# A change to a kernel

A Trainium2 kernel in raw Bass. Each change is traced through the code before it is run; then its result is given, and at the end why.

## The inputs

From the reference program:

~~~python
D_MODEL = 1024
BATCH = 1
SEQ = 512
DEPTH = 1
MIX_WIDTH = D_MODEL // 2
DN_HEADS = 4
DN_DIM = MIX_WIDTH // DN_HEADS
DN_CONV = 5
CHUNK = 64
POOL_WINDOWS = (2, 4, 8, 16)
POOL_GROUPS = 4
POOL_DIM = MIX_WIDTH // POOL_GROUPS
ML_HEADS = 4
ML_V_DIM = MIX_WIDTH // ML_HEADS
ML_QK_DIM = ML_V_DIM // 2
N_BRANCH = 3
N_EXPERTS = 32
N_GROUPS = 8
EXPERTS_PER_GROUP = N_EXPERTS // N_GROUPS
TOP_K = 2
D_EXPERT = D_MODEL // 2
MOE_BLOCK = 128
LN_EPS = 1e-5
NORM_EPS = 1e-6
SPLITS = (3 * MIX_WIDTH,
          MIX_WIDTH,
          2 * DN_HEADS,
          2 * DN_HEADS,
          MIX_WIDTH,
          ML_HEADS * ML_QK_DIM,
          ML_HEADS * ML_QK_DIM,
          MIX_WIDTH,
          MIX_WIDTH,
          2 * ML_HEADS,
          2 * ML_HEADS,
          N_BRANCH * D_MODEL)
D_IN_PROJ = sum(SPLITS)
kernel_name = 'hybrid_gdn_pool_mlstm_grouped_moe_encoder'
~~~

The reference program's inputs, by name, type and shape:

~~~text
x: float32 [1, 512, 1024]
ln_in_g: float32 [1024]
ln_in_b: float32 [1024]
w_in: float32 [1, 1024, 7200]
dn_conv_w: float32 [1, 5, 1536]
dn_a_log: float32 [1, 8]
dn_dt_bias: float32 [1, 8]
dn_norm_w: float32 [1, 512]
pool_w: float32 [1, 4, 128, 128]
pool_scale: float32 [1, 512]
ml_gate_b: float32 [1, 16]
ml_norm_w: float32 [1, 512]
w_branch: float32 [1, 3, 512, 1024]
w_out: float32 [1, 1024, 1024]
ln_mix_g: float32 [1, 1024]
ln_mix_b: float32 [1, 1024]
router_w: float32 [1024, 32]
router_b: float32 [32]
moe_w1: float32 [1, 32, 1024, 512]
moe_w3: float32 [1, 32, 1024, 512]
moe_w2: float32 [1, 32, 512, 1024]
ln_ffn_g: float32 [1, 1024]
ln_ffn_b: float32 [1, 1024]
~~~

## The kernel

This version passes the check below. Parts that the changes do not touch are left out, as marked.

~~~python
import concourse.bass as bass
from concourse import mybir
from concourse.alu_op_type import AluOpType as ALU
from contextlib import ExitStack
import numpy as np
F32 = mybir.dt.float32
F32R = mybir.dt.float32r
I32 = mybir.dt.int32
ACT = mybir.ActivationFunctionType
AX = mybir.AxisListType
P = 128
SEQ, DM = 512, 1024
NT = SEQ // P
KT = DM // P
# ... lines 15 to 25 left out
WC = KT * FE
HALF = WC // 2
NRAW, NSPLIT = 12, 3
# ... lines 29 to 39 left out
    upto, after = (j <= i), (j >= i)
# ... lines 41 to 57 left out
        half = win // 2
# ... lines 59 to 69 left out
PRODUCTS = ((0, 0), (0, 1), (1, 0))
class Chain:
    def __init__(self, eng, sem):
        self.eng, self.sem, self.n, self.base = eng, sem, 0, 0
# ... lines 74 to 89 left out
def hybrid_encoder(nc, x, ln_in_g, ln_in_b, w_in, pool_w, w_branch, w_out, ln_mix_g, ln_mix_b,
                   moe_w1, moe_w3, moe_w2, ln_ffn_g, ln_ffn_b, const, small, out):
    root = ExitStack()
    stages = [[]]
    def sem(name):
        stages[-1].append(nc.alloc_semaphore(name))
        return stages[-1][-1]
# ... lines 97 to 114 left out
    with root:
        def sb(stack, name, shape, dt=F32, side=None):
            return stack.enter_context(nc.sbuf_tensor(name, shape, dt, side=side))
# ... lines 118 to 127 left out
        mixer = ExitStack()
        yT = sb(mixer, "yT", [P, 3, NH, SEQ])
        inputs = ExitStack()
        h_part = [sb(inputs, f"h_part{i}", [P, KT, SEQ], F32R) for i in range(2)]
        attention = ExitStack()
        qkT = sb(attention, "qkT", [P, 2, NH, SEQ])
        kTok = sb(attention, "kTok", [P, NT, NH, DV])
        vTok = sb(attention, "vTok", [P, NT, NH, DV])
        beta = sb(attention, "beta", [P, NT, 8])
        cum = sb(attention, "cum", [P, NT, 24])
        gg = sb(attention, "gg", [P, NT, 24])
        mstack = ExitStack()
        mk = sb(mstack, "mk", [P, 2, SEQ])
        mq = sb(mstack, "mq", [P, NH, SEQ])
        mvx = sb(mstack, "mvx", [P, NT, NH, DV + 1])
        mrow = sb(mstack, "mrow", [P, 2, SEQ])
        acol = sb(mstack, "acol", [P, NT, 8])
        emx = sb(mstack, "emx", [P, NT, 8])
        rooms = h2[:, :, :].rearrange("p a b -> p (a b)")
        gw = [rooms[:, KT * P * i:KT * P * (i + 1)].rearrange("p (k n) -> p k n", k=KT) for i in range(2)]
        bw = [rooms[:, 2 * KT * P + NH * P * i:2 * KT * P + NH * P * (i + 1)].rearrange("p (k n) -> p k n", k=NH) for i in range(2)]
        w_rows = w_in.rearrange("(p k) n -> p k n", k=KT)
        front(nc, sem, sb, pb, cn, locals())
        next_stage()
        mlstm(nc, sem, sb, pb, cn, locals())
        next_stage()
        mstack.close()
        deltanet(nc, sem, sb, pb, cn, locals())
# ... lines 156 to 161 stand in the diff
                   norm_ready, gmul_ready, g, ln_in, lag):
    for step in range(NT + lag):
        t = step
        if t < NT:
            x_ready(t)
            for half in range(2):
                chain.add(dve.bn_stats(stats[:, t, half, :], src[:, t, 512 * half:512 * half + 512]))
            chain.wait()
            dve.bn_aggr(mv[:, t, :], stats[:, t, :, :]).then_inc(stats_ready, 1)
            dve.wait_ge(std_ready, t + 1)
            chain.link(dve.reciprocal(rstd[:, t:t + 1], rstd[:, t:t + 1]))
            dve.wait_ge(stats_ready, t + 1)
            dve.tensor_scalar(nmr[:, t:t + 1], mv[:, t, 0:1], rstd[:, t:t + 1], -1.0, ALU.mult, ALU.mult).then_inc(scale_ready, 1)
        t = step - lag
        if t >= 0:
            if t == 0:
                dve.wait_ge(ln_in, 32)
            dve.wait_ge(norm_ready, t + 1)
            dve.tensor_tensor(src[:, t, :], src[:, t, :], g, ALU.mult).then_inc(gmul_ready, 1)
def layer_norm_act(act, src, mv, rstd, nmr, eps, stats_ready, std_ready, scale_ready, norm_ready, between=None):
    for t in range(NT):
        if between is not None:
            between(t)
        act.wait_ge(stats_ready, t + 1)
        act.activation(rstd[:, t:t + 1], mv[:, t, 1:2], ACT.Sqrt, bias=eps).then_inc(std_ready, 1)
        act.wait_ge(scale_ready, t + 1)
        act.activation(src[:, t, :], src[:, t, :], ACT.Identity, scale=rstd[:, t:t + 1],
                       bias=nmr[:, t:t + 1]).then_inc(norm_ready, 1)
def front(nc, sem, sb, pb, cn, v):
# ... lines 191 to 196 left out
    st = ExitStack()
    with st:
# ... lines 199 to 211 left out
        sp = sb(st, "sp", [P, 3, NT, 16])
# ... lines 213 to 261 left out
        with nc.Block() as block:
# ... lines 263 to 284 left out
            def _(pe):
# ... lines 286 to 295 left out
                def chunk(c, between=None):
# ... lines 297 to 299 left out
                    for m in range(2):
                        if n >= 3:
                            pe.wait_ge(proj_copied, n - 2)
                        if C_MV <= starts[c] < C_MV + MW:
                            for half in range(2):
                                t = 2 * m + half
                                for k in range(KT):
                                    for a, b in PRODUCTS:
# ... lines 308 to 310 left out
                        else:
                            for k in range(KT):
                                for a, b in PRODUCTS:
# ... lines 314 to 324 left out
                for k in range(KT):
                    for a, b in PRODUCTS:
# ... lines 327 to 340 left out
                for d, tri in enumerate((cn("upto"), cn("after"))):
                    a, b = slice(4 * d, 4 * d + 4), slice(8 + 4 * d, 12 + 4 * d)
# ... lines 343 to 390 left out
            def _(act):
                act.wait_ge(eps_set, 1)
                def copy_turned(t):
                    for half in range(2):
                        act.wait_ge(turned, 2 * t + half + 1)
                        act.activation(h_part[0][:, 4 * half:4 * half + 4, t * P:(t + 1) * P],
                                       gate_banks[2 * t + half][:, :].rearrange("p (k s) -> p k s", k=4), ACT.Copy).then_inc(turn_copied, 1)
                def high(c):
# ... lines 399 to 403 left out
                    act.activation(w_part[c % 2][0], raw_room(c), ACT.Copy).then_inc(w_high, 1)
# ... lines 405 to 413 left out
                act.activation(ws_part[0], sml[:, SM_W:SM_W + KT * 32].rearrange("p (k n) -> p k n", k=KT), ACT.Copy).then_inc(ws_high, 1)
                def token_gates():
                    act.wait_ge(small_proj, 1)
                    act.activation(ab[:, :, :], gps[:, 0:128].rearrange("p (t n) -> p t n", t=NT), ACT.Copy).then_inc(small_copied, 1)
# ... lines 418 to 426 left out
                def gates(n):
                    if n == 4:
                        act.wait_ge(rows_proj, 1)
                        act.activation(nrm[0:32, 0, :], rps[0][0:32, :], ACT.Copy).then_inc(rows_copied, 1)
# ... lines 431 to 433 left out
                def copy_qkv(n):
# ... lines 435 to 437 left out
                    act.activation(raw[:, n % 3, 2:2 + SEQ], pj[n % 3][:, :], ACT.Copy).then_inc(proj_copied, 1)
# ... lines 439 to 453 left out
                for n in range(12, 16):
                    ahead(n)
                    act.wait_ge(proj_done, n + 1)
                    if n < 14:
                        act.wait_ge(rows_zero, 2)
                        for half in range(2):
                            rows = slice(QK * half, QK * half + QK)
                            last = act.activation(mq[rows, 2 * (n - 12) + half, :], pj[n % 3][rows, :], ACT.Copy)
                    else:
                        last = act.activation(mk[:, n - 14, :], pj[n % 3][:, :], ACT.Copy, scale=QK ** -0.5)
# ... lines 464 to 475 left out
                def token_copy(m):
                    act.wait_ge(tok_turned, m + 1)
                    dst = (kTok if m < 4 else vTok)[:, m % 4, :, :]
                    act.activation(dst, tp[m % 2][:, :].rearrange("p (h e) -> p h e", h=NH), ACT.Copy).then_inc(tok_copied, 1)
                square(0)
                for n in range(16, 20):
# ... lines 482 to 485 left out
                    for half in range(2):
                        last = act.activation(mvx[:, tiles + half, heads:heads + 2, 0:DV], src[:, half], ACT.Copy)
# ... lines 488 to 490 left out
                for n in range(20, 24):
# ... lines 492 to 495 left out
                    act.activation(up[:, 8:8 + SEQ], pj[n % 3][:, :], ACT.Copy).then_inc(proj_copied, 1)
# ... lines 497 to 507 left out
                for n in range(28, 32):
# ... lines 509 to 513 left out
                    act.activation(yT[:, 1, g, :], rps[g % 2][:, :], ACT.Copy,
                                   scale=sml[:, SM_NORM + 4 + g:SM_NORM + 5 + g]).then_inc(pool_done, 1)
            @block.vector
            def _(dve):
# ... lines 518 to 529 left out
                def low(c):
# ... lines 531 to 533 left out
                    dve.tensor_tensor(w_part[c % 2][1], raw_room(c), w_part[c % 2][0].bitcast(F32), ALU.subtract).then_inc(w_low_dve, 1)
                for n in range(2 * NT):
# ... lines 536 to 538 left out
                    at = (slice(None), slice(4 * half, 4 * half + 4), slice(t * P, (t + 1) * P))
                    dve.wait_ge(turn_copied, n + 1)
                    dve.tensor_tensor(h_part[1][at], gate_banks[n][:, :].rearrange("p (k s) -> p k s", k=4),
                                      h_part[0][at].bitcast(F32), ALU.subtract).then_inc(turn_low, 1)
                low(1)
                dve.wait_ge(ws_high, 1)
                dve.tensor_tensor(ws_part[1], sml[:, SM_W:SM_W + KT * 32].rearrange("p (k n) -> p k n", k=KT),
                                  ws_part[0].bitcast(F32), ALU.subtract).then_inc(ws_low, 1)
                def gates():
# ... lines 548 to 564 left out
                    dve.tensor_tensor(gg[:, :, 8:16], sp[:, 2, :, 8:16], sp[:, 1, :, 8:16], ALU.subtract).then_inc(gates_done, 1)
# ... lines 566 to 568 left out
                    for t in range(1, NT):
                        u = NT - 1 - t
                        first = dve.tensor_tensor(others[:, t, 0:4], others[:, t - 1, 0:4], gg[:, t - 1, 8:12], ALU.add)
                        second = dve.tensor_tensor(others[:, u, 4:8], others[:, u + 1, 4:8], gg[:, u + 1, 12:16], ALU.add)
                        if t < NT - 1:
                            chain.add(first)
                            chain.link(second)
                        else:
                            first.then_inc(gates_done, 1)
                            second.then_inc(gates_done, 1)
# ... lines 579 to 597 left out
                dve.tensor_tensor(acol[:, :, :], gg[:, :, 16:24], cum[:, :, 16:24], ALU.subtract).then_inc(a_done, 1)
# ... lines 599 to 622 left out
            def _(pool):
# ... lines 624 to 633 left out
                for c in POOL_LOW:
                    pool.wait_ge(proj_done, 2 * (c - 1))
                    pool.wait_ge(w_high, c + 1)
                    pool.tensor_tensor(w_part[c % 2][1], raw_room(c), w_part[c % 2][0].bitcast(F32), ALU.subtract).then_inc(w_low_pool, 1)
# ... lines 638 to 640 left out
                for g in range(4):
# ... lines 642 to 655 left out
                    pool.tensor_tensor(yT[:, 1, g, :], w, up[:, 8:8 + SEQ], ALU.subtract).then_inc(pooled, 1)
                    pool.wait_ge(pooled, g + 1)
def mlstm(nc, sem, sb, pb, cn, v):
    sml, epsc, yT, mq, mvx, mrow, acol, emx = (v[k] for k in ("sml", "epsc", "yT", "mq", "mvx", "mrow", "acol", "emx"))
    ident = v["ident"]
    st = ExitStack()
    with st:
# ... lines 663 to 680 left out
        with nc.Block() as block:
# ... lines 682 to 736 left out
            def _(act):
                def copy_scores(h):
                    if h >= 2:
                        act.wait_ge(weighted, 2 * (h - 1))
                    for j in range(NT):
                        n = 4 * h + j
                        act.wait_ge(score_done, n + 1)
                        act.activation(scores[:, h % 2, j, :], qb[n % 2][:, :], ACT.Copy).then_inc(score_copied, 1)
# ... lines 745 to 779 left out
            def _(dve):
# ... lines 781 to 828 left out
                def norm(h):
                    for t in range(NT):
                        g = h * NT + t
                        o = hs[:, t, h, :]
                        dve.tensor_scalar(o, o, mv[:, g, 0:1], rstd[:, g:g + 1], ALU.subtract, ALU.mult).then_inc(mnormed, 1)
# ... lines 834 to 846 left out
def deltanet(nc, sem, sb, pb, cn, v):
# ... lines 848 to 850 left out
    st = ExitStack()
    NB = 2 * NT
    BATCH = [(m % 2, m // 2 if m % 2 == 0 else NT - 1 - m // 2) for m in range(NB)]
    with st:
# ... lines 855 to 930 left out
        def tile(t):
            return slice(t * P, (t + 1) * P)
        def heads(ap):
            return ap[:, :].rearrange("p (h e) -> p h e", h=NH)
        def halves(ap, l, side):
            return ap.rearrange("p h (n s b) -> p h n s b", s=2, b=LEVELS[l])[:, :, :, side, :]
# ... lines 937 to 942 left out
        with nc.Block() as block:
# ... lines 944 to 981 left out
            def _(pe):
                pe.wait_ge(s_zero, 2)
                for op in order:
                    if op[0] == "fill":
                        what, c, r, k = op[1:]
                        if what == "gate":
# ... lines 988 to 992 left out
                            for a, b in PRODUCTS:
# ... lines 994 to 1104 left out
            def _(act):
                act.wait_ge(eg_arg, 1)
                act.activation(eg[:, :, :, :], eg[:, :, :, :], ACT.Exp).then_inc(eg_ready, 1)
                def high(g):
# ... lines 1109 to 1113 left out
                    act.activation(gw_part[g % 2][0], gw[g % 2], ACT.Copy).then_inc(gw_high, 1)
                high(0)
                high(1)
                for op in order:
# ... lines 1118 to 1144 left out
                    elif kind == "turn":
                        act.wait_ge(turn_done, m + 1)
                        act.activation(tn[:, m % 4, :, :], heads(pr[1]), ACT.Copy).then_inc(tn_copied, 1)
                    elif kind == "again":
                        l = op[2]
                        act.wait_ge(again_done, at_again(m, l) + 1)
                        act.activation(halves(tn[:, m % 4, :, :], l, d), halves(heads(lv[d]), l, d), ACT.Copy).then_inc(again_copied, 1)
                    elif kind == "y1":
                        act.wait_ge(y1_done, at_level(m, op[2]) + 1)
                        act.wait_ge(y1_cleared, at_level(m, op[2]) + 1)
                        act.activation(halves(y1s[:, d, :, :], op[2], d), packed(lv[d], 0, op[2]),
                                       ACT.Copy).then_inc(y1_copied, 1)
                    elif kind == "write" and m < NB // 2:
                        act.wait_ge(o_done, m + 1)
                        act.activation(oT[:, :, tile(t)], heads(sc[m % 2]), ACT.Copy).then_inc(o_taken, 1)
# ... lines 1160 to 1171 left out
            def _(dve):
# ... lines 1173 to 1176 left out
                chain.add(dve.tensor_tensor(eg[:, :, 1, :], cum[:, :, 8:16], cum[:, :, 0:8], ALU.subtract))
                chain.wait()
                dve.tensor_copy(eg[:, :, 2, :], cum[:, :, 8:16]).then_inc(eg_arg, 1)
                def low(g):
# ... lines 1181 to 1185 left out
                    dve.tensor_tensor(gw_part[g % 2][1], gw[g % 2], gw_part[g % 2][0].bitcast(F32), ALU.subtract).then_inc(gw_low, 1)
                low(0)
                low(1)
                for op in order:
# ... lines 1190 to 1210 left out
                    col = slice(4 * d, 4 * d + 4)
                    if kind == "gram":
# ... lines 1213 to 1216 left out
                        chain.link(dve.tensor_tensor(dd, heads(pr[0]), bc(cum[:, t, col], 2, P), ALU.subtract))
# ... lines 1218 to 1235 left out
                    elif kind == "p2":
# ... lines 1237 to 1239 left out
                        dve.tensor_tensor(old, old, packed(lv[d], 1, l), ALU.subtract).then_inc(t_updated, 1)
                    elif kind == "read":
# ... lines 1242 to 1245 left out
                        dve.tensor_tensor(r, vTok[:, t, :, :], r, ALU.subtract).then_inc(r_ready, 1)
# ... lines 1247 to 1289 left out
                        pool.tensor_tensor(ot[:, i % 2, :, :], mt[:, m % 4, :, :], bc(cn(f"level{d}_{LEVELS[l]}"), 1, NH),
                                           ALU.mult).then_inc(ot_ready, 1)
def weight_units(count):
    units = []
    for e in range(count + 1):
        if e < count:
            units += [("w1", e, 0), ("w1", e, 1), ("w3", e, 0), ("w3", e, 1)]
        if e >= 1:
            units += [("w2", e - 1, 0), ("w2", e - 1, 1)]
    return units
def carve(room, *sizes):
    views, at = [], 0
    for n in sizes:
        views.append(room[:, at:at + n])
        at += n
    return views
def back(nc, sem, sb, pb, cn, v):
    w_in, w_branch, w_out = v["w_in"], v["w_branch"], v["w_out"]
    cst, sml, epsc, yT, h2 = (v[k] for k in ("cst", "sml", "epsc", "yT", "h2"))
    ident, ones = v["ident"], v["ones"]
    raw = v["wraw"]
    dram = {name: v["moe_" + name].rearrange("e (p k) n -> e p (k n)", p=P) for name in ("w1", "w3", "w2")}
    FT = FE // P
    TE = NT * NE
    st = ExitStack()
    with st:
        with ExitStack() as first:
            hT = sb(first, "h2T", [P, KT, SEQ])
            small_a = sb(first, "small_a", [P, HALF])
# ... lines 1319 to 1324 stand in the diff
        xg = sb(st, "xg", [SLOTS, 2, DM])
        xs = sb(st, "xs", [P, 2, KT, 2, SLOTS], F32R)
        hc = sb(st, "hc", [P, 2, FE])
        s1, sl, s3, act_t = (sb(st, n, [P, FT, SLOTS]) for n in ("s1", "sl", "s3", "act_t"))
        ys = sb(st, "ys", [SLOTS, 2, DM])
        rows_all = sb(st, "rows_all", [SLOTS, 2, NE + OVER], I32)
        flag = sb(st, "flag", [1, 1 + OVER], I32)
        gate_tok = sb(st, "gate_tok", [P, 2, NT])
        stats, mv, rstd = sb(st, "stats2", [P, NT, 2, 6]), sb(st, "mv2", [P, NT, 2]), sb(st, "rstd2", [P, NT])
        onek = sb(st, "onek", [P, 2, NT, NE])
        wo = raw[:, 8:12, :].rearrange("p (r a) (b n) -> p r (a b) n", r=2, n=512)
        merged = raw[:, 6:8, :].rearrange("p a (b n) -> p (a b) n", n=SEQ)
        free_at = COFF["upto"][0]
        lng, lnb = cst[:, free_at:free_at + DM], cst[:, free_at + DM:free_at + 2 * DM]
        sco, posk, sk = carve(cst[:, free_at + 2 * DM:], TE, 2 * NT, 4 * NT)
        sco, sk = sco.rearrange("p (t e) -> p t e", t=NT), sk.rearrange("p (a t) -> p a t", a=4)
        gf, bf, scratch = lng, lnb, cst[:, free_at:free_at + 2 * DM]
        sel, rank, mask, earlier, m23, table, place_one = carve(
            small_a, TE, TE, TE, 5 * NE, NE, 2 * NT * 2 * NE, 2 * NT * SLOTS)
        gw_col, bw_col = carve(place_one, KT * NE, KT * NE)
        lgt, pk, hi, lo, g3, gm, gts, sums, gcol, bcol, bias = carve(
            small_b, TE, 2 * TE, 2 * NT * NG, 2 * NT * NG, 3 * NT * NG, 2 * NT, 6 * NT * NG, 2 * NE, KT, KT, NE)
        tok = lambda ap: ap.rearrange("p (t e) -> p t e", t=NT)
        sel, rank, mask, lgt = tok(sel), tok(rank), tok(mask), tok(lgt)
        earlier = earlier.rearrange("p (t e) -> p t e", t=NT + 1)
        table = table.rearrange("p (i c e) -> p i c e", c=2, e=NE)
        place_one = place_one.rearrange("p (i s) -> p i s", s=SLOTS)
        pk = pk.rearrange("p (i e) -> p i e", e=NE)
        hi, lo = (r.rearrange("p (g a) -> p g a", a=2) for r in (hi, lo))
# ... lines 1354 to 1375 left out
        cp = pb(st, "cp")
        yp, gp, lp = [hb[0], hb[1], yb[0]], gb, tx
        AT_ROWS = TE + NE
        AT_SPARE = AT_ROWS + 2 * NE
        AT_SUMS = AT_SPARE + 2 * OVER
        class Count:
            def __init__(self, sem, base=0):
                self.sem, self.base = sem, base
        class Signals:
            def __init__(self, first=None):
                units = len(weight_units(NE))
                self.by_name = {}
                def put(name, total):
                    self.by_name[name] = Count(sem("moe_" + name)) if first is None else Count(first.by_name[name].sem, total)
                    return self.by_name[name]
                self.w_in = [put(f"w_in{i}", 16 * (units // NRAW)) for i in range(NRAW)]
                self.gathered = [put(f"gathered{i}", 8 * NE) for i in range(2)]
                self.scattered = [put(f"scattered{i}", 8 * NE) for i in range(2)]
                self.hi_done, self.lo_done, self.split_used = (put(n, 4 * NE) for n in ("hi_done", "lo_done", "split_used"))
                self.w2_used, self.y_ready = put("w2_used", 2 * NE), put("y_ready", 2 * NE)
                (self.x_turned, self.xhi_done, self.xlo_done, self.h1_copied, self.h3_copied, self.h1_turned, self.h3_turned,
                 self.h1_summed, self.h3_summed, self.silu_done, self.act_done) = (put(n, NE) for n in (
                     "x_turned", "xhi_done", "xlo_done", "h1_copied", "h3_copied", "h1_turned", "h3_turned",
                     "h1_summed", "h3_summed", "silu_done", "act_done"))
        assert len(weight_units(NE)) % NRAW == 0
        S = Signals()
        S2 = Signals(S)
        kept_in, wo_in, h_in = [sem(f"kept_in{i}") for i in range(KT // 2)], [sem(f"wo_in{i}") for i in range(2)], [sem(f"h_in{i}") for i in range(NT)]
# ... lines 1404 to 1409 stand in the diff
            sem(n) for n in ("mg_turned", "mg_turn_copied", "mg_logits", "mg_logit_set", "mg_scores"))
        mask_done, earlier_done, pos_done = sem("mg_mask"), sem("mg_earlier"), sem("mg_pos")
        table_done, place_done, rows_summed, rows_done = (sem("mg_" + n) for n in ("table", "place", "rows_summed", "rows"))
        spare_done, spare_summed, over_ready = sem("mg_spare"), sem("mg_spare_summed"), sem("mg_over_ready")
        zeroed = sem("moe_zeroed")
        y_in = [sem(f"y_in{t}") for t in range(NT)]
        lnf_in, out_stored = sem("ln3_in"), sem("out_done")
        fstats_ready, fstd_ready, o_ready = (sem(f"ln3_{n}") for n in ("stats", "std", "o"))
        dve_chain = sem("back_dve_chain")
        def wait(eng, count, value):
            if value > 0:
                eng.wait_ge(count.sem, count.base + value)
        def place_of(units, which, e, half):
            q = units.index((which, e, half))
            return q % NRAW, 16 * (q // NRAW + 1)
        def split_unit(e, which, half):
            return 4 * e + (0 if which == "w1" else 2) + half
        def first_weights(sp, places):
            for q in places:
                which, e, half = weight_units(NE)[q]
                sp.dma_start(raw[:, q, :], dram[which][e][:, half * HALF:(half + 1) * HALF]).then_inc(S.w_in[q].sem, 16)
        def sync_program(sp, S, count, expert, begun, between=None):
            units = weight_units(count)
            for q, (which, e, half) in enumerate(units):
                if q < begun:
                    continue
                if q >= NRAW:
                    before, eb, hb_ = units[q - NRAW]
# ... lines 1438 to 1441 left out
                sp.dma_start(raw[:, q % NRAW, :], expert(sp, dram[which], e)[:, half * HALF:(half + 1) * HALF])\
# ... lines 1443 to 1466 left out
        def tensor_program(pe, S, count, between=None):
# ... lines 1468 to 1474 left out
            def first_products(e, which, half):
# ... lines 1476 to 1484 left out
                for kk in range(4):
                    lhs = xs[:, e % 2, 4 * half + kk, :, :].rearrange("p a s -> p (a s)")
                    cols = slice(kk * FE, (kk + 1) * FE)
                    pe.matmul(bank[:, :], lhs, whi[:, u % NSPLIT, cols], start=(half == 0 and kk == 0), stop=False)
                    last = pe.matmul(bank[:, :], lhs, wlo[:, u % NSPLIT, cols], start=False, stop=(half == 1 and kk == 3))
# ... lines 1490 to 1502 left out
            def second_products(e, half):
# ... lines 1504 to 1508 left out
                for kk in range(2):
                    k = 2 * half + kk
                    for c in range(2):
                        cols = slice(kk * DM + c * 512, kk * DM + c * 512 + 512)
# ... lines 1513 to 1533 left out
        def scalar_program(act, S, count):
            units = weight_units(count)
            def high(u):
# ... lines 1537 to 1540 left out
                wait(act, S.split_used, u + 1 - NSPLIT)
                act.activation(whi[:, u % NSPLIT, :], raw[:, room, :], ACT.Copy).then_inc(S.hi_done.sem, 1)
            def x_high(e):
                wait(act, S.x_turned, e + 1)
                wait(act, S.split_used, 4 * (e - 1))
                act.activation(xs[:, e % 2, :, 0, :], tx[:, :].rearrange("p (k s) -> p k s", k=KT), ACT.Copy).then_inc(S.xhi_done.sem, 1)
            def copy_h1(e):
                wait(act, S.split_used, 4 * e + 2)
                wait(act, S.h1_turned, e)
                act.activation(hc[:, 0, :], hb[0][:, :], ACT.Copy).then_inc(S.h1_copied.sem, 1)
            def copy_h3(e):
                wait(act, S.split_used, 4 * e + 4)
                wait(act, S.h3_turned, e)
                act.activation(hc[:, 1, :], hb[1][:, :], ACT.Copy).then_inc(S.h3_copied.sem, 1)
# ... lines 1555 to 1558 left out
            def take_y(e):
                wait(act, S.w2_used, 2 * e + 2)
                wait(act, S.scattered[e % 2], 16 * (e // 2))
                for c in range(2):
                    act.activation(ys[:, e % 2, c * 512:c * 512 + 512], yb[c][0:SLOTS, :], ACT.Copy).then_inc(S.y_ready.sem, 1)
# ... lines 1564 to 1581 left out
        def vector_program(dve, S, count, begun=0, between=None):
            units = weight_units(count)
            def low(u):
# ... lines 1585 to 1588 left out
                dve.tensor_tensor(wlo[:, u % NSPLIT, :], raw[:, room, :], whi[:, u % NSPLIT, :].bitcast(F32), ALU.subtract).then_inc(S.lo_done.sem, 1)
            def x_low(e):
                wait(dve, S.xhi_done, e + 1)
                dve.tensor_tensor(xs[:, e % 2, :, 1, :], tx[:, :].rearrange("p (k s) -> p k s", k=KT),
                                  xs[:, e % 2, :, 0, :].bitcast(F32), ALU.subtract).then_inc(S.xlo_done.sem, 1)
# ... lines 1594 to 1607 left out
            x_low(0)
            for e in range(count + 1):
                if e >= 1:
                    product(e - 1)
                low(4 * e + 2)
                low(4 * e + 3)
                low(4 * e + 4)
                if e + 1 < count:
                    x_low(e + 1)
                if e < count:
                    sum_h1(e)
                low(4 * e + 5)
                if between is not None:
                    between(e)
        def blocks_left(eng):
            eng.wait_ge(over_ready, 1)
            return eng.value_load(flag[0:1, 0:1], min_val=0, max_val=OVER)
        def further(eng, w, e):
            ex = eng.value_load(flag[0:1, e + 1:e + 2], min_val=0, max_val=NE - 1)
            return w[bass.ds(ex, 1)].rearrange("o p n -> (o p) n")
        with nc.Block() as block:
            @block.sync
            def _(sp):
                for row, col in ((v["ln_mix_g"], gcol), (v["ln_mix_b"], bcol)):
                    sp.dma_start(col, row.rearrange("o (p k) -> (o p) k", k=KT)).then_inc(col_in, 16)
                for c in range(KT):
                    sp.dma_start(sig[:, c, :], v["kept_dram"][0, c]).then_inc(kept_in[c // 2], 16)
                    sp.dma_start(merged[:, c, :], v["kept_dram"][1, c]).then_inc(kept_in[c // 2], 16)
                for half in range(2):
# ... lines 1637 to 1650 stand in the diff
                def between(q):
                    if q == 6 * 8:
                        sp.wait_ge(over_ready, 1)
                        sp.dma_start(gf, v["ln_ffn_g"].to_broadcast([P, DM])).then_inc(lnf_in, 16)
                        sp.dma_start(bf, v["ln_ffn_b"].to_broadcast([P, DM])).then_inc(lnf_in, 16)
                sync_program(sp, S, NE, lambda eng, w, e: w[e], NRAW, between)
                left = blocks_left(sp)
                all_scattered(sp, S, NE)
                with sp.If(left > 0):
                    sync_program(sp, S2, OVER, further, 0)
                    all_scattered(sp, S2, OVER)
                for t in range(NT):
                    sp.dma_start(yr[:, t, :, :], v["y_dram"].rearrange("(s q) d -> s q d", q=2)[t * P:(t + 1) * P, :, :]).then_inc(y_in[t], 16)
                for t in range(NT):
                    sp.wait_ge(o_ready, t + 1)
                    sp.dma_start(v["out"][t * P:(t + 1) * P, :], h2[:, t, :]).then_inc(out_stored, 16)
                sp.wait_ge(out_stored, 16 * NT)
            @block.tensor
            def _(pe):
                for c in range(KT):
                    if c >= 3:
                        pe.wait_ge(part_done, c - 2)
                    for k in range(NH):
                        last = pe.matmul(yp[c % 3][:, :], h2[:, k, c * P:(c + 1) * P], yT[:, 0, k, :],
                                         start=(k == 0), stop=(k == NH - 1))
# ... lines 1676 to 1691 stand in the diff
                    pe.wait_ge(res_done, 2 * t + 2)
                    for half in range(2):
                        if t >= 1:
                            pe.wait_ge(turn_copied, 2 * t + half - 1)
                        for k in range(4):
                            last = pe.transpose(gp[half][:, k * P:(k + 1) * P], h2[:, t, 4 * half + k::KT], ident)
                        last.then_inc(turned, 1)
                def logits(t):
                    if t == NT - 1:
                        pe.wait_ge(logit_set, t)
                    for k in range(KT):
                        if k % 4 == 0:
                            pe.wait_ge(turn_copied, 2 * t + k // 4 + 1)
                        last = pe.matmul(lp[:, t * NE:(t + 1) * NE], hT[:, k, t * P:(t + 1) * P], wc[:, k, :],
                                         start=(k == 0), stop=(k == KT - 1))
                    last.then_inc(logit_done, 1)
                for t in range(NT):
                    project(t, 0)
                    if t >= 1:
                        turn(t - 1)
                    if t == 2:
                        pe.wait_ge(router_set, 1)
                    if t >= 2:
                        logits(t - 2)
                    if t < NT - 1:
                        project(t, 1)
                    else:
                        project(t, 1, range(4))
                        logits(t - 1)
                        project(t, 1, range(4, KT))
                turn(NT - 1)
                logits(NT - 1)
                pe.wait_ge(mask_done, 1)
                pe.matmul(cp[:, 0:TE], cn("before"), mask.rearrange("p t e -> p (t e)"), start=True, stop=False)
                pe.wait_ge(earlier_done, 4)
                pe.matmul(cp[:, 0:TE], ones, earlier[:, 0:NT, :].rearrange("p t e -> p (t e)"), start=False, stop=True)
                pe.matmul(cp[:, TE:TE + NE], ones, earlier[:, NT, :], start=True, stop=True).then_inc(pos_done, 1)
                pe.wait_ge(table_done, 1)
                for i in range(2 * NT):
                    if i % NT == 0:
                        pe.wait_ge(place_done, i // NT + 1)
                    last = pe.matmul(cp[0:SLOTS, AT_ROWS:AT_ROWS + 2 * NE], place_one[:, i, :],
                                     table[:, i, :, :].rearrange("p c e -> p (c e)"), start=(i == 0), stop=(i == 2 * NT - 1))
                last.then_inc(rows_summed, 1)
                def between(e):
                    if e == 2:
                        pe.wait_ge(spare_done, 1)
                        for i in range(2 * NT):
                            last = pe.matmul(cp[0:SLOTS, AT_SPARE:AT_SPARE + 2 * OVER], spare_one[:, i, :],
                                             spare_table[:, i, :, :].rearrange("p c b -> p (c b)"), start=(i == 0), stop=(i == 2 * NT - 1))
                        last.then_inc(spare_summed, 1)
                tensor_program(pe, S, NE, between)
                left = blocks_left(pe)
                with pe.If(left > 0):
                    all_scattered(pe, S, NE)
# ... lines 1747 to 1752 stand in the diff
                        act.activation(hT[:, 4 * half:4 * half + 4, t * P:(t + 1) * P],
                                       gp[half][:, :].rearrange("p (k s) -> p k s", k=4), ACT.Copy).then_inc(turn_copied, 1)
                    if t == NT - 1:
                        copy_turned(0)
                    act.wait_ge(stats_ready, t + 1)
                    act.activation(rstd[:, t:t + 1], mv[:, t, 1:2], ACT.Sqrt, bias=epsc[:, 0:1]).then_inc(std_ready, 1)
                    if t < NT - 1:
                        copy_turned(0)
                    copy_turned(1)
                act.wait_ge(logit_set, NT)
                act.activation(sco, lgt, ACT.Sigmoid).then_inc(score_done, 1)
                scalar_program(act, S, NE)
                left = blocks_left(act)
                with act.If(left > 0):
                    all_scattered(act, S, NE)
                    scalar_program(act, S2, OVER)
                for t in range(NT):
                    act.wait_ge(fstats_ready, t + 1)
                    act.activation(rstd[:, t:t + 1], mv[:, t, 1:2], ACT.Sqrt, bias=epsc[:, 3:4]).then_inc(fstd_ready, 1)
            @block.vector
            def _(dve):
                chain = Chain(dve, dve_chain)
                chain.add(dve.memset(earlier[:, 0, :], 0.0))
                rk = rank.rearrange("p t (g e) -> p (t g) e", e=EPG)
                chain.add(dve.tensor_copy(rk, bc(cn("place"), 1, NT * NG)))
                dve.wait_ge(col_in, 32)
                wr = sml[:, SM_RW:SM_RW + KT * NE].rearrange("p (k n) -> p k n", k=KT)
                chain.add(dve.tensor_tensor(wc, wr, bc(gcol, 2, NE), ALU.mult))
                chain.link(dve.tensor_tensor(bwc, wr, bc(bcol, 2, NE), ALU.mult))
                chain.add(dve.tensor_reduce(sums[:, 0:NE], wc.rearrange("p k e -> p e k"), AX.X, ALU.add))
                chain.link(dve.tensor_reduce(sums[:, NE:2 * NE], bwc.rearrange("p k e -> p e k"), AX.X, ALU.add))
# ... lines 1784 to 1795 stand in the diff
                def residual(t, half):
                    n = 2 * t + half
                    dve.wait_ge(out_done, n + 1)
                    r = h2[:, t, half * 512:half * 512 + 512]
                    dve.scalar_tensor_tensor(r, r, ALPHA, yp[n % 3][:, :], ALU.mult, ALU.add).then_inc(res_done, 1)
                def router_logits(t):
                    dve.wait_ge(logit_done, max(t, NT - 2) + 1)
                    dve.scalar_tensor_tensor(lgt[:, t, :], lp[:, t * NE:(t + 1) * NE], rstd[:, t:t + 1], bias,
                                             ALU.mult, ALU.add).then_inc(logit_set, 1)
                def scaled(t):
                    chain.add(dve.scalar_tensor_tensor(h2[:, t, :], h2[:, t, :], mv[:, t, 0:1], lng, ALU.subtract, ALU.mult))
                def shifted(t):
                    dve.scalar_tensor_tensor(h2[:, t, :], h2[:, t, :], rstd[:, t:t + 1], lnb, ALU.mult, ALU.add).then_inc(h2_ready, 1)
                for t in range(NT):
                    dve.wait_ge(h_in[t], 16)
                    residual(t, 0)
                    if t == NT - 1:
                        for before in range(t):
                            router_logits(before)
                    residual(t, 1)
                    dve.wait_ge(res_done, 2 * t + 2)
                    for half in range(2):
                        chain.add(dve.bn_stats(stats[:, t, half, :], h2[:, t, 512 * half:512 * half + 512]))
                    chain.wait()
                    dve.bn_aggr(mv[:, t, :], stats[:, t, :, :]).then_inc(stats_ready, 1)
                    dve.wait_ge(stats_ready, t + 1)
                    dve.wait_ge(std_ready, t + 1)
                    chain.link(dve.reciprocal(rstd[:, t:t + 1], rstd[:, t:t + 1]))
                    if t == 0:
# ... lines 1825 to 1842 left out
                def later_wins(s):
                    chain.add(dve.tensor_tensor(rk[:, :, s:], rk[:, :, s:], gt_by[s - 1], ALU.subtract))
# ... lines 1845 to 1894 left out
                for k in range(2):
                    i = slice(NT * k, NT * k + NT)
# ... lines 1897 to 1899 left out
                dve.tensor_tensor(wlo[:, 0, :], raw[:, 0, :], whi[:, 0, :].bitcast(F32), ALU.subtract).then_inc(S.lo_done.sem, 1)
# ... lines 1901 to 1903 left out
                def spare_rows():
# ... lines 1905 to 1911 left out
                    chain.add(dve.tensor_tensor(extra[:, 2, :], extra[:, 1, :], extra[:, 0, :], ALU.subtract))
# ... lines 1913 to 1945 left out
                        spare_rows()
                    if e == 3:
                        spare_experts()
                vector_program(dve, S, NE, 1, between)
                left = blocks_left(dve)
                with dve.If(left > 0):
                    all_scattered(dve, S, NE)
                    vector_program(dve, S2, OVER)
                def taken(t):
                    dve.wait_ge(y_in[t], 16)
                    r = h2[:, t, :]
                    chain.link(dve.scalar_tensor_tensor(r, yr[:, t, 0, :], gate_tok[:, 0, t:t + 1], r, ALU.mult, ALU.add))
                    chain.link(dve.scalar_tensor_tensor(r, yr[:, t, 1, :], gate_tok[:, 1, t:t + 1], r, ALU.mult, ALU.add))
                    for half in range(2):
                        chain.add(dve.bn_stats(stats[:, t, half, :], h2[:, t, 512 * half:512 * half + 512]))
                    chain.wait()
                    dve.bn_aggr(mv[:, t, :], stats[:, t, :, :]).then_inc(fstats_ready, 1)
                    dve.wait_ge(fstats_ready, t + 1)
                def normed(t):
                    r = h2[:, t, :]
                    chain.link(dve.scalar_tensor_tensor(r, r, mv[:, t, 0:1], gf, ALU.subtract, ALU.mult))
                    dve.wait_ge(fstd_ready, t + 1)
                    chain.link(dve.reciprocal(rstd[:, t:t + 1], rstd[:, t:t + 1]))
                    dve.scalar_tensor_tensor(r, r, rstd[:, t:t + 1], bf, ALU.mult, ALU.add).then_inc(o_ready, 1)
                dve.wait_ge(lnf_in, 32)
                for t in range(NT):
                    taken(t)
                    normed(t)
# ... lines 1974 to 1980 stand in the diff
                pool.wait_ge(h2_out, 16 * NT)
                pool.wait_ge(rows_done, 1)
                pool_program(pool, S, NE, 0)
                left = blocks_left(pool)
                all_scattered(pool, S, NE)
                with pool.If(left > 0):
                    pool_program(pool, S2, OVER, NE)
                    all_scattered(pool, S2, OVER)
def kernel(**inputs):
    import numpy as _np
    import concourse.bacc as _bacc
    from concourse import mybir as _mybir
    from concourse.bass_utils import run_bass_kernel_spmd as _run
    a = {k: _np.asarray(v) for k, v in inputs.items()}
    rows = lambda t: _np.broadcast_to(_np.reshape(t, (1, -1)), (P, t.size))
    by_part = lambda t: _np.reshape(t, (P, -1))
    column = lambda t: _np.reshape(t, (-1, P)).T
    w_in = a["w_in"][0]
    gate_cols = _np.concatenate([w_in[:, C_A:C_A + 16], w_in[:, C_I:C_I + 16]], axis=1)
    small = _np.concatenate([
        _np.reshape(_np.transpose(_np.reshape(a["dn_conv_w"][0], (TAPS, 12, P)), (2, 1, 0)), (P, 60)),
        column(a["dn_norm_w"][0]), column(a["pool_scale"][0]), column(a["ml_norm_w"][0]),
        by_part(gate_cols), rows(a["dn_a_log"][0]), rows(a["dn_dt_bias"][0]), rows(a["ml_gate_b"][0]),
        rows(a["router_b"]), by_part(a["router_w"])], axis=1)
    arrays = {
        "x": a["x"][0], "ln_in_g": a["ln_in_g"][None], "ln_in_b": a["ln_in_b"][None], "w_in": w_in,
        "pool_w": a["pool_w"][0], "w_branch": a["w_branch"][0], "w_out": a["w_out"][0],
        "ln_mix_g": a["ln_mix_g"], "ln_mix_b": a["ln_mix_b"], "moe_w1": a["moe_w1"][0], "moe_w3": a["moe_w3"][0],
# ... lines 2009 to 2023 left out
~~~

## The check

Each version is built for the chip and then run in the instruction-level simulator with its race detector on. The run must end, and the outputs must be finite and agree with the reference within bounds. A version can fail by a data race, a semaphore race, a deadlock, NaN or inf, wrong values, a read of memory that it has not written, or a refusal by the build. The simulator fills memory that was never written with NaN and refuses most reads of bytes that still belong to an earlier tile.

## Change 1, to the kernel above

~~~diff
--- before.py
+++ after.py
@@ -156,6 +156,10 @@
         next_stage()
         attention.close()
         inputs.close()
+        with ExitStack() as early:
+            wo_lo = sb(early, "wo_lo", [P, 2, KT, 512], F32R, side="right")
+            merged_lo = sb(early, "merged_lo", [P, KT, SEQ], F32R, side="right")
+            wo_hi = sb(early, "wo_hi", [P, 2, KT, 512], F32R, side="right")
         wraw = sb(root, "wraw", [P, NRAW, HALF], side="right")
         back(nc, sem, sb, pb, cn, locals())
 def layer_norm_dve(dve, chain, src, stats, mv, rstd, nmr, x_ready, stats_ready, std_ready, scale_ready,
@@ -1319,6 +1323,10 @@
             sig = sb(first, "sig", [P, KT, SEQ])
             small_b = sb(first, "small_b", [P, 2 * FE])
         v["mixer"].close()
+        with ExitStack() as second:
+            sb(second, "below_merged_hi", [P, NSPLIT * 2 * HALF])
+            merged_hi = sb(second, "merged_hi", [P, KT, SEQ], F32R)
+        merged_part, wo_part = (merged_hi, v["merged_lo"]), (v["wo_hi"], v["wo_lo"])
         with ExitStack() as last:
             yr = sb(last, "yr", [P, NT, 2, DM])
         whi, wlo = sb(st, "whi", [P, NSPLIT, HALF], F32R), sb(st, "wlo", [P, NSPLIT, HALF], F32R)
@@ -1404,6 +1412,7 @@
         ln_in, col_in, h2_out = sem("ln2_in"), sem("ln2_col_in"), sem("h2_out")
         branch_done, part_done, merged_sum = (sem("mg_" + n) for n in ("branch_done", "part_done", "merged_sum"))
         col_scaled, col_summed = sem("mg_col_scaled"), sem("mg_col_summed")
+        merged_high, merged_low, wo_high, wo_low = (sem("mg_" + n) for n in ("merged_high", "merged_low", "wo_high", "wo_low"))
         out_done, res_done, router_set = sem("mg_out_done"), sem("mg_res_done"), sem("mg_router_set")
         stats_ready, std_ready, h2_ready = (sem(f"ln2_{n}") for n in ("stats", "std", "h"))
         turned, turn_copied, logit_done, logit_set, score_done = (
@@ -1637,14 +1646,14 @@
                     sp.dma_start(wo[:, half, :, :], w_out.rearrange("(k p) n -> p k n", p=P)[:, :, half * 512:half * 512 + 512]).then_inc(wo_in[half], 16)
                 sp.dma_start(lng, v["ln_mix_g"].to_broadcast([P, DM])).then_inc(ln_in, 16)
                 sp.dma_start(lnb, v["ln_mix_b"].to_broadcast([P, DM])).then_inc(ln_in, 16)
-                first_weights(sp, range(6))
+                first_weights(sp, range(2))
                 sp.wait_ge(branch_done, KT)
                 for t in range(NT):
                     sp.dma_start(h2[:, t, :], v["h_dram"][t * P:(t + 1) * P, :]).then_inc(h_in[t], 16)
                 for t in range(NT):
                     if t == NT - 1:
                         sp.wait_ge(out_done, 2 * NT)
-                        first_weights(sp, range(6, 8))
+                        first_weights(sp, range(2, 8))
                     sp.wait_ge(h2_ready, t + 1)
                     sp.dma_start(v["h2_dram"][t * P:(t + 1) * P, :], h2[:, t, :]).then_inc(h2_out, 16)
                 first_weights(sp, range(8, NRAW))
@@ -1676,16 +1685,18 @@
                     last.then_inc(branch_done, 1)
                 pe.wait_ge(col_scaled, 1)
                 pe.matmul(cp[:, AT_SUMS:AT_SUMS + 2 * NE], ones, sums, start=True, stop=True).then_inc(col_summed, 1)
-                pe.wait_ge(merged_sum, KT)
                 def project(t, half, ks=range(KT)):
                     n = 2 * t + half
                     if n < 2:
-                        pe.wait_ge(wo_in[half], 16)
+                        pe.wait_ge(wo_low, 4 * half + 4)
                     if n >= 3:
                         pe.wait_ge(res_done, n - 2)
                     for k in ks:
-                        last = pe.matmul(yp[n % 3][:, :], merged[:, k, t * P:(t + 1) * P], wo[:, half, k, :],
-                                         start=(k == 0), stop=(k == KT - 1))
+                        if n == 0:
+                            pe.wait_ge(merged_low, k + 1)
+                        for a, b in PRODUCTS:
+                            last = pe.matmul(yp[n % 3][:, :], merged_part[a][:, k, t * P:(t + 1) * P], wo_part[b][:, half, k, :],
+                                             start=(k == 0 and a + b == 0), stop=(k == KT - 1 and a == 1))
                     if k == KT - 1:
                         last.then_inc(out_done, 1)
                 def turn(t):
@@ -1747,6 +1758,13 @@
                     tensor_program(pe, S2, OVER)
             @block.scalar
             def _(act):
+                for c in range(KT):
+                    if c % 4 == 0:
+                        act.wait_ge(wo_in[c // 4], 16)
+                    act.activation(wo_part[0][:, c // 4, 2 * (c % 4):2 * (c % 4) + 2, :], wo[:, c // 4, 2 * (c % 4):2 * (c % 4) + 2, :],
+                                   ACT.Copy).then_inc(wo_high, 1)
+                    act.wait_ge(merged_sum, c + 1)
+                    act.activation(merged_hi[:, c, :], merged[:, c, :], ACT.Copy).then_inc(merged_high, 1)
                 for t in range(NT):
                     def copy_turned(half):
                         act.wait_ge(turned, 2 * t + half + 1)
@@ -1784,12 +1802,24 @@
                 chain.add(dve.tensor_scalar(sums[:, 0:NE], sums[:, 0:NE], 1.0 / DM, None, ALU.mult))
                 chain.wait()
                 dve.sem_inc(col_scaled, 1)
+                def merged_rest(c):
+                    dve.wait_ge(merged_high, c + 1)
+                    dve.tensor_tensor(merged_part[1][:, c, :], merged[:, c, :], merged_hi[:, c, :].bitcast(F32), ALU.subtract).then_inc(merged_low, 1)
+                def weight_rest(c):
+                    ks = slice(2 * (c % 4), 2 * (c % 4) + 2)
+                    dve.wait_ge(wo_high, c + 1)
+                    dve.tensor_tensor(wo_part[1][:, c // 4, ks, :], wo[:, c // 4, ks, :], wo_part[0][:, c // 4, ks, :].bitcast(F32),
+                                      ALU.subtract).then_inc(wo_low, 1)
                 for c in range(KT):
                     dve.wait_ge(kept_in[c // 2], 64)
                     dve.wait_ge(branch_done, c + 1)
                     dve.tensor_tensor(sig[:, c, :], sig[:, c, :], yp[c % 3][:, :], ALU.mult).then_inc(part_done, 1)
                     dve.wait_ge(part_done, c + 1)
                     dve.tensor_tensor(merged[:, c, :], merged[:, c, :], sig[:, c, :], ALU.add).then_inc(merged_sum, 1)
+                    if c >= 1:
+                        merged_rest(c - 1)
+                    weight_rest(c)
+                merged_rest(KT - 1)
                 dve.wait_ge(col_summed, 1)
                 chain.add(dve.tensor_copy(bias, cp[:, AT_SUMS + NE:AT_SUMS + 2 * NE]))
                 dve.tensor_tensor(wc, wc, bc(cp[:, AT_SUMS:AT_SUMS + NE], 1, KT), ALU.subtract).then_inc(router_set, 1)
@@ -1974,7 +2004,7 @@
             @block.gpsimd
             def _(pool):
                 v["zero_last"](pool)
-                pool.wait_ge(merged_sum, KT)
+                pool.wait_ge(out_done, 2 * NT)
                 for i in range(2):
                     pool.memset(xg[:, i, :], 0.0).then_inc(zeroed, 1)
                 pool.wait_ge(zeroed, 2)
~~~

### Trace

1. The hunks, in order.
 - Setup: `wo_lo`, `merged_lo` and `wo_hi` go on the right side in a stack that closes before `wraw` is allocated.
 - `back`: `merged_hi` is placed on the left above a 48 KiB filler, and that stack closes too.
 - Four semaphores: `merged_high`, `merged_low`, `wo_high`, `wo_low`.
 - Sync: weights 2 to 5 now load after `out_done`.
 - PE: the wait `merged_sum, KT` goes; `project` becomes three F32R products with waits on `wo_low` and `merged_low`; banks `yp[n % 3]`.
 - Scalar: a loop of high copies. Vector: `merged_rest` and `weight_rest`.
 - Pool: the wait before zeroing `xg` becomes `out_done, 2 * NT`.

2. Right-side addresses. HALF = 8·512/2 = 2048 floats, 8 KiB; `wraw` is 96 KiB ending at the top T of that side. `wo_lo` takes T-32..T (KiB), `merged_lo` T-48..T-32, `wo_hi` T-80..T-48. In `raw` slots these are 8..11, 6..7 and 2..5. Slots 8..11 are `wo` and slots 6..7 are `merged`, so both low parts are formed in place, element over element. Does the in-place write hit a read still due? ACT reads `wo` chunk c before `wo_high` c+1, and `weight_rest(c)` waits for exactly that. `merged` has the same pair in `merged_high`. Both are ordered.

3. Left-side addresses from the mixer base: yT 0..24, hT 24..40, small_a 40..48, sig 48..64, small_b 64..68. The filler covers 0..48, so `merged_hi` is 48..64, exactly `sig`, with the same 2 KiB per c. `sig[:, c, :]` is last read by the add that increments `merged_sum` to c+1; ACT waits `merged_sum, c + 1` before writing `merged_hi[:, c, :]`. For c = 0, 4 and 7 this closes.
 Later, `whi`/`wlo` take 0..48 and `xg` starts at 48, over `merged_hi`; the pool's new wait on `out_done` 8 places the memset after the last projection. `xs` follows from the gathered rows, behind that same pool program.

4. Weight loads. Units 0 and 1 go early into slots 0 and 1, outside every new buffer. Units 2 to 7 go after `out_done` 8, when PE has finished with slots 2..7; units 8..11 come after that. Does `out_done` need those weights? `project` reads only `wo_part` and `merged_part`, and SP waits `h2_ready` 1..3 first, which need only projections. No cycle is visible.

5. ACT against DVE, first trip: ACT waits `wo_in[0]` 16, makes `wo_high` 1, waits `merged_sum` 1, makes `merged_high` 1. DVE c = 0: `merged_sum` 1, `weight_rest(0)` on `wo_high` 1. c = 1: `merged_sum` 2, `merged_rest(0)` on `merged_high` 1, `weight_rest(1)` on `wo_high` 2. c = 4: `wo_high` 5 needs `wo_in[1]`, issued by SP before its `branch_done` wait. Last: `merged_rest(7)` on `merged_high` 8. No deadlock.

6. Arithmetic. PRODUCTS are (0,0), (0,1), (1,0): `start` holds at k = 0 for the first, `stop` at k = 7 for the third. hi·hi + hi·lo + lo·hi fits the split. The operands are F32R, written by ACT or DVE under that dtype, and each output is 512 fp32, one bank. `wo_low` 4 covers k 0..7 of half 0 (chunks 0..3, two k each), 8 covers half 1. Legal and complete.

7. The removed wait. `pe.wait_ge(merged_sum, KT)` also stood between the branch products and `project(0, 0)` in the PSUM banks. The branch loop writes `yp[c % 3]`: c = 5 to yp[2], c = 6 to yp[0], c = 7 to yp[1]. Its guard is `part_done, c - 2`, so c = 7 requires `part_done` 5, meaning DVE has read c = 0..4 only. Question: what holds `project(0, 0)`, n = 0, off yp[0] until DVE has read the c = 6 product?

8. Its waits, run by hand. `col_scaled` 1 is incremented before the DVE loop. `wo_low` 4 comes from `weight_rest(3)`, in DVE trip 3. At k = 0, `merged_low` 1 comes from `merged_rest(0)`, in DVE trip 1. The guard `n >= 3` does not apply. So with `part_done` at 5, PE may finish branch c = 7 and issue k = 0 with `start=True` into yp[0].
 DVE's read of c = 6, `dve.tensor_tensor(sig[:, c, :], sig[:, c, :], yp[c % 3][:, :], ALU.mult)`, comes in trip 6 and increments `part_done` to 7. The first PE wait that implies it is `merged_low` 6 at k = 5, since `merged_rest(5)` runs in trip 6 after that multiply. Products of k = 0..4 have no such wait.

9. Is the overlap likely as well as possible? After `part_done` 5, DVE still has in trip 4 the add, `merged_rest(3)` and a 1024-element `weight_rest(4)`, then all of trip 5 with four operations, before it reaches c = 6. PE in that time has four branch matmuls and the small `cp` one. PE can reach k = 0 well before DVE's trip-6 read. The Trainium skill's PSUM page says that the hardware neither arbitrates nor stalls when TensorE writes a bank another engine accesses, so only a semaphore or a barrier could order this pair, and none does.

10. The neighbouring banks: n = 1 writes yp[1] after n = 0 has waited `merged_low` 8, which implies `part_done` 8; n = 2 to yp[2] likewise. Only yp[0] is exposed.

11. Weighing: the SBUF aliases, counts and loads close. The unordered pair, PE's writes of yp[0] at n = 0, k = 0..4, against DVE's read of the c = 6 product, exists on every schedule as a missing order, and the overwritten branch product would also spoil `merged[:, 6, :]`. The race is met before any comparison of values. The forecast is a data race on a PSUM bank.

Verdict before the run: it fails with a data race (chance of passing: 5 in 100).

### Result

The version failed with a data race.

~~~text
PsumBankConflict: PSUM bank conflict (core 0): DVE READ(hb0) and the earlier PE WRITE(hb0) both use PSUM bank 3, partitions 0-31, and nothing orders them: the earlier instruction is PE instruction #2621 and engine DVE is only synchronized with PE instructions through #2607.
Prior Instruction I-7808 :  PE Matmult out=[dt.float32@hb0_set:[[512, 128], [1, 512]]] in=[dt.float32r@wo_hi_set+1024:[[8192, 128], [1, 512]], dt.float32r@merged_lo_set+1024:[[4096, 128], [1, 128]]] start_tensor_calc=False stop_tensor_calc=False tile_size=(128, 128) tile_position=(0, 0) 
Current Instruction I-13090 : DVE TensorTensor wait:S[mg_branch_done]>=7 out=[dt.float32@sig_set+3072:[[4096, 128], [1, 512]]] in=[dt.float32@sig_set+3072:[[4096, 128], [1, 512]], dt.float32@hb0_set:[[512, 128], [1, 512]]] op=AluOpType.mult  update:S[mg_part_done]++1
~~~

## Trying a fix

Steps 7 and 8 found it: hb0 is yp[0], sig_set+3072 is c = 6, and PE #2621 is the k = 2 product (1, 0), beyond DVE's synchronization through #2607. Before n = 0, PE must wait for part_done 7; n = 1 needs 8.

~~~diff
--- before.py
+++ after.py
@@ -1689,4 +1689,5 @@
                     n = 2 * t + half
                     if n < 2:
+                        pe.wait_ge(part_done, KT - 1 + n)
                         pe.wait_ge(wo_low, 4 * half + 4)
                     if n >= 3:
~~~

The new wait puts the c = 6 read before every n = 0 write and states the order for yp[1] too; yp[2] was read before part_done 7. DVE reaches counts 7 and 8 using branch products already issued and ACT copies that need nothing from project, so no cycle arises. No memory or increment is added. The risk left is a hidden fault in the overlaid buffers or left-out lines, though their printed orders close. Chance of passing: 88 in 100.

The patched version passed the check.

The run confirms that ordering the c = 6 read before `project(0, 0)` is enough for this check; it was not run on a chip. The patch cures the fault and keeps the split products and per-chunk copies. It gives up only the overlap of k = 0 to 4 at n = 0 with the DVE work up to that read. At n = 1 the wait for 8 is redundant after `merged_low` 8.

## Why change 1 failed

PE may rewrite a PSUM bank, in a quadrant that another engine reads, only after a wait or a barrier that implies the last read there. Before the change `pe.wait_ge(merged_sum, KT)` gave that for all three `yp` banks, because each `merged_sum` increment follows the multiply of the same c. The finer waits follow the operands of `project`, not the bank it overwrites.

A chip could be harmed too: the `start` product at k = 0 can overwrite the branch product before DVE reads it, and an overlapping read and write collide. Not run on a chip.

The trace in hindsight. Steps 7 and 8 decided it, and they hold.

Step 4 has false words: it says the `h2_ready` waits "need only projections"; the code also makes DVE wait `std_ready`, which ACT increments after `stats_ready`. Its finding of no cycle stands, since ACT's split copies need only `wo_in` and `merged_sum`, and the `turned` that `copy_turned` waits for between two `std_ready` increments comes from PE transposes, which do not read weight units 2 to 7. The calls of `shifted`, which increments `h2_ready`, stand in lines left out, so for them the finding rests on the passing run.

The patched version, which keeps the in-place splits and counts, fits the closures of steps 2, 3, 5 and 6. No second fault was named. Step 3's ordering of `xs` rests partly on the pool program, which is left out.

To carry over. When one wait on a whole loop is replaced by finer per-chunk waits, list every buffer the old wait guarded, the reused PSUM banks included, and find for the first new write to each of them a remaining wait that implies its last read.
